# A change to a kernel

A Trainium2 kernel in raw Bass. Each change is traced through the code before it is run; then its result is given, and at the end why.

## The inputs

From the reference program:

~~~python
D_MODEL = 1024
BATCH = 1
SEQ = 128
DEPTH = 2
DEC_BATCH = 1
DEC_SEQ = 512
PAST_LEN = 128
GRID_W = 64
HEAD_DIM = 64
A_HEADS = 8
A_KV_HEADS = 2
B_HEADS = 8
NA_ROWS = 8
NA_COLS = 16
Q_BLOCK = 128
ROPE_THETA = 10000.0
D_INNER = 2 * D_MODEL
SSD_HEAD_DIM = 64
SSD_HEADS = D_INNER // SSD_HEAD_DIM
SSD_GROUPS = 4
SSD_STATE = 128
SSD_CONV = 5
SSD_CHUNK = 128
D_FF = 2816
N_MOD = 9
N_ATTN_LAYERS = (DEPTH + 1) // 2
N_SSD_LAYERS = DEPTH // 2
EPS = 1e-6
A_Q = A_HEADS * HEAD_DIM
A_KV = A_KV_HEADS * HEAD_DIM
B_W = B_HEADS * HEAD_DIM
ATTN_IN = A_Q + 2 * A_KV + 3 * B_W
ATTN_OUT = A_Q + B_W
SSD_BC = SSD_GROUPS * SSD_STATE
SSD_CONV_DIM = D_INNER + 2 * SSD_BC
SSD_IN = D_INNER + SSD_CONV_DIM + 2 * SSD_HEADS
kernel_name = "hybrid_flow_gqa_natten_ssd_macaron"
~~~

The reference program's inputs, by name, type and shape:

~~~text
x_prompt: float32 [1, 128, 1024]
x_sample: float32 [1, 512, 1024]
cache_attn_k: float32 [1, 1, 128, 2, 64]
cache_attn_v: float32 [1, 1, 128, 2, 64]
cache_na_k: float32 [1, 1, 128, 8, 64]
cache_na_v: float32 [1, 1, 128, 8, 64]
state_ssd_fwd: float32 [1, 1, 32, 64, 128]
state_ssd_bwd: float32 [1, 1, 32, 64, 128]
c: float32 [1, 1024]
c_ctx: float32 [1024]
w_mod: float32 [2, 1024, 9216]
b_mod: float32 [2, 9216]
norm_pre: float32 [2, 3, 1024]
norm_post: float32 [2, 3, 1024]
ffn_w_gate: float32 [2, 2, 1024, 2816]
ffn_w_up: float32 [2, 2, 1024, 2816]
ffn_w_down: float32 [2, 2, 2816, 1024]
attn_w_in: float32 [1, 1024, 2304]
attn_w_out: float32 [1, 1024, 1024]
attn_q_norm: float32 [1, 64]
attn_k_norm: float32 [1, 64]
na_rpb: float32 [1, 8, 15, 31]
ssd_w_in: float32 [1, 1024, 5184]
ssd_conv_w: float32 [1, 5, 3072]
ssd_conv_b: float32 [1, 3072]
ssd_dt_bias: float32 [1, 64]
ssd_a_log: float32 [1, 2, 32]
ssd_d: float32 [1, 32]
ssd_norm: float32 [1, 2048]
ssd_w_out: float32 [1, 2048, 1024]
~~~

## The kernel

This version passes the check below. Parts that the changes do not touch are left out, as marked.

~~~python
import concourse.bass as bass
from concourse import mybir
from contextlib import ExitStack
import numpy as np
F32 = mybir.dt.float32
F32R = mybir.dt.float32r
ACT = mybir.ActivationFunctionType
ALU = mybir.AluOpType
AXX = mybir.AxisListType.X
D = 1024
KD = D // 128
CTX, LAT = 128, 512
T = CTX + LAT
# ... lines 14 to 22 left out
HD = 64
# ... lines 24 to 51 left out
def units_of(phases):
# ... lines 53 to 65 left out
    at, freed, tenant, events = 0, {"dve": 0, "act": 0}, {}, 0
    held = None
    for i, u in enumerate(units):
# ... lines 69 to 73 left out
        u.before = [tenant[b] for b in u.banks if b in tenant]
        for b in u.banks:
            tenant[b] = u
# ... lines 77 to 91 left out
        self.eng, self.sem, self.n = eng, sem, 0
# ... lines 93 to 101 left out
    if j == 0:
        return (0, 1)
    return ((0,) if j < BLK - 1 else ()) if second else (1,)
STATES = [(c, j, g, w) for c, (j, second) in enumerate(CHUNKS) for g in range(GROUPS) for w in state_dirs(j, second)]
class Job:
    def __init__(self, i, kind, t, b):
        self.i, self.kind, self.t, self.b = i, kind, t, b
        na = kind in ("nc", "nl")
        self.tq, self.tk, self.to = (6 + t, 10 + t, 4 + t) if na else (t, 4, t)
        self.n = {"gc": CTX, "nc": CTX, "gl": T, "nl": 2 * WIN + CTX}[kind]
        self.tiles = [(h, j) for h in range(2) for j in range(self.n // 128)]
        self.groups = [self.tiles[q:q + 4] for q in range(0, len(self.tiles), 4)]
WIN = 128
WINDOW = (0, 8, 24, 32)
def attention_jobs():
    kinds = [("gl", t, b) for t in range(4) for b in range(4)] + [("gc", t, 0) for t in range(4)]
# ... lines 118 to 132 stand in the diff
    units = units_of(phases)
    by_name = {(p.name, p.s): p for p in phases}
    last_sub = subs[-1]
    def units_in(p):
        return units[p.u0:p.u1]
    h_event = {(u.p.name[2], u.p.s, u.n // 2, h): u.event
               for u in units if u.p.name in ("guA", "guB") for h in u.hs}
    mod_at, t = {}, FIRST_MODS
    for u in units:
        if not u.place[0] and u.p.name in ("guA", "guB", "dnA"):
            mod_at[u.u] = list(range(t, min(2 * MT, t + (2 if u.p.name == "dnA" and u.p.s == 0 else 1))))
            t += len(mod_at[u.u])
    jobs = attention_jobs()
    z_units = [u for u in units if u.p.name == "sz"]
    ctx = ExitStack()
    with ctx:
        def sb(name, shape, dt=F32):
            return ctx.enter_context(nc.sbuf_tensor(name, shape, dt))
        def sem(name):
            return ctx.enter_context(nc.semaphore(name))
# ... lines 153 to 176 left out
        def at(name, shape, off, dt=F32):
            return nc.alloc_sbuf_tensor_at(name, shape, dt, offset=A0 + off)
# ... lines 179 to 181 left out
        ft = at("ft", [128, KD, T], 61440)
        sg = at("sg", [128, 2, T], 81920)
        ht = at("ht", [128, T], 87040)
        ssq = ht
        first_products = at("first_products", [128, D], 81920)
        sc = (at("sc0", [128, D], 2 * HB), at("sc1", [128, D], 89600))
        cst = sb("cst", [128, 3 * 128])
        gqk = sb("gqk", [128, 2])
        ident, hones, rotm = cst[:, 0:128], cst[:, 128:256], cst[:, 256:384]
        pt = at("pt", [128, 18, T], 0)
        kc = at("kc", [128, 5, 128], 46080)
        vc = at("vc", [128, 5 * 128], 48640)
        trig = at("trig", [128, 2, LAT], 51200)
        vt = at("vt", [128, BLK, 128], 55296)
        vb = at("vb", [128, 512], 57856)
        vn = at("vn", [128, 8, 512], 59904)
# ... lines 198 to 203 stand in the diff
        def at_m(name, shape, off, dt=F32):
            return nc.alloc_sbuf_tensor_at(name, shape, dt, offset=M0 + off)
        xs = at("xs", [128, XT + BCT, T], 0)
        zb = at("zb", [128, 4, T], 51200)
        pad = at("pad", [128, 2, T + 8], 61440)
        cv = at("cv", [128, 2, T + 4], 66624)
        xdt = at("xdt", [128, 2, 512], 61440)
        xw = at("xw", [128, 512], 65536)
        eb = at("eb", [128, 2, 512], 67584)
        cbt = at("cbt", [128, 2, 512], 71680)
        btok = at("btok", [128, 512], 75776)
        so = at("so", [128, 2, 512], 77824)
        tri = at("tri", [128, 4, 128], 81920)
        dtt = at("dtt", [128, BLK, 64], 83968)
        da = at("da", [128, BLK, 64], 85248)
        wdt = at("wdt", [128, 2, BLK, 32], 86528)
# ... lines 220 to 232 left out
        st = sb("st", [128, 4, 4, 2])
        P = ctx.enter_context(nc.psum_tensor("P", [128, 8, 512], F32))
# ... lines 235 to 264 left out
        g_sum = sem("g_sum")
        g_tot = sem("g_tot")
        g_rt = sem("g_rt")
        g_dg = sem("g_dg")
        g_rb = sem("g_rb")
        attn_in = sem("attn_in")
        at_free = sem("at_free")
        tb_in = [sem("tb_in0"), sem("tb_in1")]
        kv_out = sem("kv_out")
        hq_sq = sem("hq_sq")
        hq_sum = sem("hq_sum")
        hq_log = sem("hq_log")
        hq_root = sem("hq_root")
        hq_norm = sem("hq_norm")
        rot_done = sem("rot_done")
        roped = sem("roped")
# ... lines 281 to 293 stand in the diff
        st_in = sem("st_in")
        sb_spill = sem("sb_spill")
        sb_back = [sem("sb_back3"), sem("sb_back4")]
        st_out = [sem("st_out0"), sem("st_out1")]
        z_out = [sem("z_out%d" % i) for i in range(4)]
        z_back = [sem("z_back0"), sem("z_back1"), sem("z_back2")]
        pad_done = sem("pad_done")
        conv_step = sem("conv_step")
        conv_done = sem("conv_done")
        xs_done = sem("xs_done")
        sp_dve = sem("sp_dve")
        sp_act = sem("sp_act")
        dt_tr = sem("dt_tr")
        da_done = sem("da_done")
        dec_sum = sem("dec_sum")
        dec_exp = sem("dec_exp")
# ... lines 310 to 332 left out
        block = ctx.enter_context(nc.Block())
        def two(ap):
            return ap.rearrange("p (b c) -> p b c", b=2)
        def acc(u):
            return P[:, u.banks[0]:u.banks[0] + 2, 0:C] if len(u.hs) == 2 else P[:, u.banks[0], 0:C]
        def tokens(ap, u):
            return two(ap) if len(u.hs) == 2 else half(ap, u.hs[0])
        def half(ap, h):
            return ap[:, C * h:C * h + C]
        def bc_last(ap, n):
            return ap.rearrange("p (a o) -> p a o", o=1).to_broadcast([ap.shape[0], ap.shape[1], n])
        def bc_mid(ap, n):
            return ap.rearrange("p (o b) -> p o b", o=1).to_broadcast([ap.shape[0], n, ap.shape[1]])
        def chunk(j):
            return slice(128 * j, 128 * j + 128)
        def flat(s):
# ... lines 349 to 359 stand in the diff
            return ap.rearrange("p (c r) -> p r c", r=8)
        def queries(ap, job):
            t0 = CTX + 128 * job.b if job.kind in ("gl", "nl") else 0
            return ap[:, t0:t0 + 128]
        PRE, POST = 0, 1
        def norm_no(kind, s):
            return 2 * s + kind
        def norm_bank(kind, s, h):
            return 6 if kind == POST or (s == 0 and h) else 7
        def norm_scale(kind, s, h):
            return P[:, norm_bank(kind, s, h), 0:C]
        def norm_total(kind, s, h):
            return P[:, norm_bank(kind, s, h), C:C + 3]
        ADDED = {PRE: (2, 4, 6), POST: (1, 2, 3, 4, 5, 6)}
        DIRECT = {PRE: (1, 3, 5, 7), POST: (7,)}
        def added_before(kind, s):
# ... lines 376 to 381 left out
        SIDES = (((0, 0, CTX), (1, CTX, C)), ((1, C, T),))
# ... lines 383 to 392 left out
        def _(sp):
# ... lines 394 to 411 left out
            def attention_inputs(p):
                sp.wait_ge(unit_done, p.u0)
                for dst, src in ((gqk[:, :], d["gqk"]), (kc[:, :, :], d["kc"]),
# ... lines 415 to 420 left out
            def ssd_states(p):
# ... lines 422 to 426 left out
                n_ctx = sum(1 for c, *_ in STATES if c < 3)
# ... lines 428 to 440 left out
            mods_due = sorted(mod_at)
# ... lines 442 to 466 left out
        def _(pool):
# ... lines 468 to 480 left out
            def ssd():
# ... lines 482 to 484 left out
                def decay_operand(i):
                    c, j, g = ITEMS[i]
                    for w in range(2):
                        if i:
                            pool.wait_ge(seg_done, 2 * (i - 1) + w + 1)
                        G.tensor_tensor(rb[:, w, :].rearrange("p (h l) -> p h l", h=GH), bc_mid(tri[:, w, :], GH),
                                        bc_last(da[:, j, 32 * w + GH * g:32 * w + GH * g + GH], 128), ALU.mult).then_inc(rb_done, 1)
                def weighted(c, j, g, w):
# ... lines 493 to 495 left out
                    G.tensor_tensor(xw[:, :].rearrange("p (h q) -> p h q", h=GH),
                                    xtok[:, 512 * g:512 * g + 512].rearrange("p (h q) -> p h q", h=GH),
                                    bc_last(wdt[:, w, j, GH * g:GH * g + GH], HD), ALU.mult).then_inc(xw_done, 1)
                for c, (j, second) in enumerate(CHUNKS):
# ... lines 500 to 502 left out
                    for g in range(GROUPS):
                        if second:
# ... lines 505 to 507 left out
                            for w in range(2):
                                if i:
                                    pool.wait_ge(diag_done, i)
                                G.tensor_tensor(xdt[:, w, :].rearrange("p (h q) -> p h q", h=GH),
                                                xtok[:, 512 * g:512 * g + 512].rearrange("p (h q) -> p h q", h=GH),
                                                bc_last(dtt[:, j, 32 * w + GH * g:32 * w + GH * g + GH], HD),
                                                ALU.mult).then_inc(xdt_done, 1)
                        for w in state_dirs(j, second):
                            weighted(c, j, g, w)
            def window(s, place, s_next):
# ... lines 518 to 522 left out
                if where == "L1" and s_next is not None:
                    for k in SQUARES[0].get(i, ()):
# ... lines 525 to 529 left out
            for u in units:
# ... lines 531 to 533 left out
                if u.place[0] == "F0" and s:
                    for k in SQUARES[1].get(u.place[1], ()):
# ... lines 536 to 541 left out
        def _(act):
            def high(u):
# ... lines 544 to 547 left out
                nc.scalar.copy(wh[:, u.u % SPLITS, 0:n], raw[:, u.u % 2, 0:n]).then_inc(hi_done, 1)
# ... lines 549 to 561 left out
            def post_factor(s, k):
                act.wait_ge(fac_ready, 2 * s + 2)
                act.wait_ge(sq_done[0], KD * norm_no(POST, s) + k + 1)
                for c, t0, t1 in SIDES[0]:
                    ins = nc.scalar.activation(ft[:, k, t0:t1], ft[:, k, t0:t1], ACT.Identity, scale=gp[:, k, c:c + 1])
                ins.then_inc(fac_done, 1)
            def root(kind, s, h):
                act.wait_ge(tot_done[h], norm_no(kind, s) + 1)
                act.wait_ge(consts, 1)
                nc.scalar.activation(r3[:, h, 0, :], norm_total(kind, s, h), ACT.Sqrt, bias=eps[:, 0:1], scale=1.0 / D).then_inc(rt_done[h], 1)
# ... lines 572 to 579 left out
            def window0(s, i, last):
# ... lines 581 to 586 left out
                if s < last_sub:
                    for k in SQUARES[0].get(i, ()):
# ... lines 589 to 591 left out
                    for pair in NORMED[0].get(i, ()):
                        for k in (2 * pair, 2 * pair + 1):
                            shifted(s + 1, 0, k)
            def window1(s, i, last):
# ... lines 596 to 598 left out
                for k in SQUARES[1].get(i, ()):
# ... lines 600 to 602 left out
                for pair in NORMED[1].get(i, ()):
                    for k in (2 * pair, 2 * pair + 1):
                        shifted(s, 1, k)
            def head_square(k):
# ... lines 607 to 609 left out
                nc.scalar.square(sqb[:, k % 2, :], pt[:, k, :]).then_inc(hq_sq, 1)
            def head_root(k):
                r = rsb[:, k % 2, :]
                act.wait_ge(hq_sum, k + 1)
                if k >= 2:
                    act.wait_ge(hq_norm, k - 1)
                nc.scalar.activation(two(r), P[:, 6:8, 0:C], ACT.Ln, bias=eps[:, 0:1], scale=1.0 / HD).then_inc(hq_log, 1)
                act.wait_ge(hq_log, k + 1)
                nc.scalar.activation(r, r, ACT.Exp, scale=-0.5).then_inc(hq_root, 1)
            def prepare(i):
                if i == 0:
                    head_square(0)
                if i < 5:
                    head_root(i)
                    if i < 4:
                        head_square(i + 1)
            def load_bias(t):
                act.dma_start(tb[t % 2][:, :], d["bias"][t]).then_inc(tb_in[t % 2], 16)
            def exps(job):
                i, q = job.i, job.i % 4
# ... lines 630 to 636 stand in the diff
            def turn(job):
                i = job.i
                if i >= 2:
                    act.wait_ge(pv_done, i - 1)
# ... lines 641 to 647 stand in the diff
                act.dma_start(d["kv"][:, 0:2, :], pt[:, 4:6, 0:CTX]).then_inc(kv_out, 16)
                act.dma_start(d["kv"][:, 2:10, :], pt[:, 10:18, 0:CTX]).then_inc(kv_out, 16)
                load_bias(0)
                for f in range(4):
                    act.wait_ge(v_tr, f + 1)
                    nc.scalar.copy(vn[:, :, 128 * f:128 * f + 128], flat(f).rearrange("p (b c) -> p b c", b=8)).then_inc(v_cp, 1)
                act.wait_ge(v_tr, 5)
# ... lines 655 to 667 stand in the diff
                A(em[0:64, 0, 0:T], rb[0:64, 0, 0:T], ACT.Exp).then_inc(sp_act, 1)
                act.wait_ge(sp_dve, 2)
                A(rb[0:64, 1, 0:T], em[0:64, 1, 0:T], ACT.Ln).then_inc(sp_act, 1)
                act.wait_ge(ssd_in, 48)
                A(arow, arow, ACT.Exp).then_inc(sp_act, 1)
                act.wait_ge(dec_sum, 1)
                nc.scalar.copy(rt[0:64, :], flat(0)[0:64, 0:T]).then_inc(dec_exp, 1)
                A(wdt[:, :, :, :], P[:, 2, 0:320].rearrange("p (w j h) -> p w j h", w=2, j=BLK), ACT.Exp).then_inc(dec_exp, 1)
                A(cd[:, :, :], P[:, 3, 0:320].rearrange("p (j h) -> p j h", j=BLK), ACT.Exp).then_inc(dec_exp, 1)
                def decays(i):
                    for w in range(2):
                        act.wait_ge(seg_done, 2 * i + w + 1)
                        if i:
                            act.wait_ge(diag_done, i)
                        A(em[:, w, :], P[:, 2 * w:2 * w + 2, :].rearrange("p b c -> p (b c)"), ACT.Exp).then_inc(e_done, 1)
                for c, (j, second) in enumerate(CHUNKS):
                    for k in range(5):
                        act.wait_ge(prep_tr, 5 * c + k + 1)
                        if c:
                            if k < 4:
                                act.wait_ge(xw_done, sum(1 for x in STATES if x[0] < c))
                                act.wait_ge(xdt_done, 2 * sum(1 for x in ITEMS if x[0] < c)) if c > 3 else None
                            else:
                                act.wait_ge(s_sum, sum(1 for x in STATES if x[0] < c))
                        dst = xtok[:, 512 * k:512 * k + 512] if k < 4 else btok[:, :]
                        nc.scalar.copy(dst, P[:, 6 + k % 2, :]).then_inc(prep_cp, 1)
# ... lines 694 to 714 left out
                nc.scalar.activation(r5[:, 0, :], P[:, 7, 256:256 + BLK], ACT.Sqrt, bias=eps[:, 0:1], scale=1.0 / (128 * ZT)).then_inc(g_rt, 1)
                for f in range(ZT):
                    act.wait_ge(y_norm, f + 1)
                    nc.scalar.copy((xh if f < KD else yh)[:, f % KD, :], xs[:, f, :]).then_inc(y_high, 1)
# ... lines 719 to 731 left out
            for u in units:
# ... lines 733 to 755 left out
                elif p.name == "sx":
# ... lines 757 to 759 left out
                    nc.scalar.copy(pad[:, b, 2:2 + CTX], acc(u)[:, 0, 0:CTX])
                    nc.scalar.copy(pad[:, b, CTX + 6:C + 6], acc(u)[:, 0, CTX:C])
                    nc.scalar.copy(pad[:, b, C + 6:T + 6], acc(u)[:, 1, :]).then_inc(pad_done, 1)
# ... lines 763 to 766 left out
                    nc.scalar.activation(xs[:, n, 0:CTX], cv[:, b, 0:CTX], ACT.Silu)
                    nc.scalar.activation(xs[:, n, CTX:T], cv[:, b, CTX + 4:T + 4], ACT.Silu).then_inc(xs_done, 1)
# ... lines 769 to 784 left out
        def _(dve):
# ... lines 786 to 795 left out
            def spread(kind, s, h):
# ... lines 797 to 799 left out
                V.tensor_tensor(dg[:, h, :, :], bc_mid(ident, 3), bc_last(r3[:, h, 1, :], 128), ALU.mult).then_inc(dg_done[h], 1)
            def update(s, h, pair):
                dve.wait_ge(rb_ready[h], norm_no(POST, s) + 1)
                k = 2 * pair
                scale = norm_scale(POST, s, h)
                f2 = ft[:, k:k + 2, C * h:C * h + C]
                if h == 0:
                    dve.wait_ge(fac_done, KD * s + k + 2)
                    me(V.tensor_tensor(f2, f2, bc_mid(scale, 2), ALU.mult))
                else:
                    for j in (k, k + 1):
                        me(V.scalar_tensor_tensor(half(ft[:, j, :], h), half(ft[:, j, :], h), gp[:, j, 1:2], scale,
                                                  ALU.mult, ALU.mult))
# ... lines 813 to 815 left out
            def normed(s, h, k):
                dve.wait_ge(rb_ready[h], norm_no(PRE, s) + 1)
                for c, t0, t1 in SIDES[h]:
                    ins = V.scalar_tensor_tensor(ft[:, k, t0:t1], x[:, k, t0:t1], ga[:, k, c:c + 1],
                                                 norm_scale(PRE, s, h)[:, t0 - C * h:t1 - C * h], ALU.mult, ALU.mult)
# ... lines 821 to 827 left out
            def window0(s, i):
                if i == 0:
                    spread(POST, s, 0)
                for pair in UPDATE[0].get(i, ()):
                    update(s, 0, pair)
                if s < last_sub:
                    if i == PRE_SCALE[0]:
                        spread(PRE, s + 1, 0)
                    for pair in NORMED[0].get(i, ()):
# ... lines 837 to 841 left out
            def window1(s, i):
# ... lines 843 to 846 left out
                for pair in UPDATE[1].get(i, ()):
# ... lines 848 to 850 left out
                for pair in NORMED[1].get(i, ()):
# ... lines 852 to 856 left out
            def mod_tile(t):
# ... lines 858 to 862 left out
                for c in range(2):
                    V.scalar_tensor_tensor(products if c == 0 else w, w, 1.0, sc[c][:, :], ALU.mult, ALU.mult,
                                           accum_out=mod[:, t, c:c + 1]).then_inc(mod_mac, 1)
            def head_norm(k):
                dve.wait_ge(attn_in, 16 * 4)
                dve.wait_ge(hq_root, k + 1)
                V.scalar_tensor_tensor(pt[:, k, :], pt[:, k, :], gqk[:, k // 4:k // 4 + 1], rsb[:, k % 2, :],
                                       ALU.mult, ALU.mult).then_inc(hq_norm, 1)
            def rope(k):
                dve.wait_ge(rot_done, k + 1)
                dve.wait_ge(hq_norm, k + 1)
                V.tensor_tensor(turned[:, :], P[:, 6, :], trig[:, 1, :], ALU.mult).then_inc(at_free, 1)
                me(V.tensor_tensor(pt[:, k, CTX:T], pt[:, k, CTX:T], trig[:, 0, :], ALU.mult))
                me.wait()
                dve.wait_ge(at_free, k + 1)
                V.tensor_tensor(pt[:, k, CTX:T], pt[:, k, CTX:T], turned[:, :], ALU.add).then_inc(roped, 1)
# ... lines 879 to 882 left out
                if i < 5:
                    head_norm(i)
                if i == 6:
                    dve.wait_ge(va_tr, 1)
                    V.tensor_copy(vt[:, :, :], flat(3)[:, 0:T].rearrange("p (b c) -> p b c", b=BLK)).then_inc(at_free, 1)
            def front(job):
                i, q = job.i, job.i % 4
                mx, nm = st[:, 0, q, :], st[:, 1, q, :]
                dve.wait_ge(qk_done, i + 1)
                if job.kind == "nl":
                    w = (0, 1, 1, 2)[job.b]
                    dve.wait_ge(tb_in[job.t % 2], 16 * (job.t // 2 + 1))
                    table = tb[job.t % 2].rearrange("p (h w c) -> p h w c", h=2, w=3)[:, :, w, :]
                    me(V.tensor_tensor(score(job)[:, :, 0:2 * WIN], score(job)[:, :, 0:2 * WIN], table, ALU.add))
                    me.wait()
# ... lines 898 to 931 stand in the diff
                neg, ln = rb[0:64, 0, 0:T], rb[0:64, 1, 0:T]
                dve.wait_ge(freed["dve"], u_dt.freed)
                me(V.tensor_scalar(m, v, 0.0, None, ALU.max))
                me(V.tensor_scalar(neg, v, -1.0, None, ALU.mult))
                me.wait()
                V.tensor_tensor(neg, neg, v, ALU.min).then_inc(sp_dve, 1)
                dve.wait_ge(sp_act, 1)
                V.tensor_scalar(u, e, 1.0, None, ALU.add).then_inc(sp_dve, 1)
                dve.wait_ge(sp_dve, 2)
                me(V.tensor_scalar(neg, u, -1.0, 1e-30, ALU.add, ALU.max))
                me.wait()
                me(V.tensor_scalar(v, neg, 1e-30, None, ALU.is_equal))
                me(V.reciprocal(neg, neg))
                me.wait()
                dve.wait_ge(sp_act, 2)
                me(V.tensor_tensor(neg, neg, ln, ALU.mult))
# ... lines 948 to 950 left out
                me(V.tensor_tensor(neg, neg, e, ALU.mult))
# ... lines 952 to 959 left out
                V.scalar_tensor_tensor(da[:, :, :], dtt[:, :, :], -1.0, bc_mid(arow, BLK), ALU.mult, ALU.mult).then_inc(da_done, 1)
                dve.wait_ge(dec_exp, 3)
                for w in range(2):
                    ins = V.tensor_tensor(wdt[:, w, :, :], wdt[:, w, :, :], dtt[:, :, 32 * w:32 * w + 32], ALU.mult)
                ins.then_inc(wdt_done, 1)
                dve.wait_ge(st_in, 32)
                def take_state(c, j, g, w):
                    n = STATES.index((c, j, g, w))
                    cols = slice(512 * g, 512 * g + 512)
# ... lines 969 to 976 left out
                    decay = bc_last(cd[:, j, 32 * w + GH * g:32 * w + GH * g + GH], HD)
                    if w == 0:
                        src = dst = sf[:, cols]
                    else:
                        src, dst = sbw[:, (4 - j) % 2, cols], sbw[:, (5 - j) % 2, cols]
# ... lines 982 to 985 left out
                    me(V.tensor_tensor(heads(dst), heads(src), decay, ALU.mult))
                    me.wait()
                    V.tensor_tensor(dst, dst, P[:, 7, :], ALU.add).then_inc(s_done, 1)
                for c, (j, second) in enumerate(CHUNKS):
# ... lines 990 to 996 left out
                    for w in range(2):
                        V.tensor_tensor(cbt[:, w, :].rearrange("p (g l) -> p g l", g=GROUPS),
                                        P[:, 7, :].rearrange("p (g l) -> p g l", g=GROUPS),
                                        bc_mid(tri[:, w, :], GROUPS), ALU.mult).then_inc(cbt_done, 1)
                    dve.wait_ge(cbt_done, 2 * (c - 2))
                    for g in range(GROUPS):
                        i = ITEMS.index((c, j, g))
                        for w in range(2):
                            dve.wait_ge(e_done, 2 * i + w + 1)
                            m3 = em[:, w, :].rearrange("p (h l) -> p h l", h=GH)
                            V.tensor_tensor(m3, m3, bc_mid(cbt[:, w, 128 * g:128 * g + 128], GH), ALU.mult).then_inc(m_done, 1)
                        if j:
                            for w in range(2):
                                n = 2 * (i - GROUPS) + w
                                dve.wait_ge(eb_done, n + 1)
                                V.tensor_tensor(eb[:, w, :], eb[:, w, :], P[:, 5, :], ALU.mult).then_inc(offm_done, 1)
# ... lines 1013 to 1016 left out
                        me(V.tensor_tensor(y, y, bc_last(dvec[:, 4 * g:4 * g + 4], 128), ALU.mult))
# ... lines 1018 to 1026 left out
                for f in range(ZT):
                    i = f // 2
                    dve.wait_ge(z_back[i % 3], 16 * (i // 3 + 1))
                    V.tensor_tensor(xs[:, f, :], xs[:, f, :], zin[:, i % 3, f % 2, :], ALU.mult).then_inc(gated, 1)
# ... lines 1031 to 1033 left out
                V.tensor_tensor(rs[:, :].rearrange("p (b c) -> p b c", b=BLK), bc_mid(ident, BLK),
                                bc_last(r5[:, 1, :], 128), ALU.mult).then_inc(g_dg, 1)
                dve.wait_ge(g_rb, 1)
                scale = flat(3)[:, 0:T]
                dve.wait_ge(gated, ZT)
                dve.wait_ge(g_sq, ZT)
                for f in range(ZT + 1):
                    if f < ZT:
                        V.scalar_tensor_tensor(xs[:, f, :], xs[:, f, :], gvec[:, f:f + 1], scale, ALU.mult, ALU.mult).then_inc(y_norm, 1)
# ... lines 1043 to 1056 left out
            def pre_factor(s):
                m0 = SHIFT[s]
                with_bias(m0, 2 * KD)
                V.scalar_tensor_tensor(ga[:, :, :], mod[:, m0 + KD:m0 + 2 * KD, :], 1.0, npre[:, s, :, :],
                                       ALU.add, ALU.mult).then_inc(fac_ready, 1)
            def post_factor(s):
                m0 = SHIFT[s] + 2 * KD
                with_bias(m0, KD)
                V.scalar_tensor_tensor(gp[:, :, :], mod[:, m0:m0 + KD, :], 1.0 if s % 3 == 1 else 0.5, npost[:, s, :, :],
                                       ALU.mult, ALU.mult).then_inc(fac_ready, 1)
# ... lines 1067 to 1076 left out
            for u in units:
# ... lines 1078 to 1102 left out
                if p.name in ("guA", "guB"):
                    if n % 2:
# ... lines 1105 to 1109 left out
                        V.tensor_tensor(t, acc(u), tokens(sg[:, e % 2, :], u), ALU.mult).then_inc(freed["dve"], 2 * len(u.hs))
# ... lines 1111 to 1114 left out
                elif p.name == "ain":
                    if n < 6:
                        ins = V.tensor_copy(tokens(pt[:, n, :], u), acc(u))
                    else:
                        factor = HD ** -0.5 if n < 10 else 1.0
                        turned_grid = grid_columns(pt[:, n, CTX:T])
                        if u.hs[0] == 0:
                            V.tensor_scalar(pt[:, n, 0:CTX], P[:, u.banks[0], 0:CTX], factor, None, ALU.mult)
                            ins = V.tensor_scalar(turned_grid[:, 0:3, :], grid(P[:, u.banks[0], CTX:C]), factor, None, ALU.mult)
                        if u.hs[-1] == 1:
                            ins = V.tensor_scalar(turned_grid[:, 3:8, :], grid(P[:, u.banks[-1], 0:C]), factor, None, ALU.mult)
# ... lines 1126 to 1130 left out
                elif p.name == "sx":
# ... lines 1132 to 1134 left out
                    for k in range(5):
                        src = pad[:, b, k:k + T + 4]
                        if k == 0:
                            V.tensor_scalar(cv[:, b, :], src, w[:, 0:1], w[:, 5:6], ALU.mult, ALU.add).then_inc(freed["dve"], 2)
                            dve.wait_ge(freed["dve"], u.freed)
                        else:
                            ins = V.scalar_tensor_tensor(cv[:, b, :], src, w[:, k:k + 1], cv[:, b, :], ALU.mult, ALU.add)
# ... lines 1142 to 1148 left out
                for t in mod_at.get(u.u, ()):
# ... lines 1150 to 1157 left out
        def _(pe):
# ... lines 1159 to 1165 left out
            def total(kind, s, h, k):
                first = k == DIRECT[kind][0]
                if k == KD - 1:
                    pe.wait_ge(ssq_add[h], added_before(kind, s) + len(ADDED[kind]))
                    sq_total(kind, s, h, 0, first, False)
# ... lines 1171 to 1173 left out
                else:
                    sq_total(kind, s, h, k, first, False).then_inc(sq_sum[h], 1)
            def spread(kind, s, h):
                scale = norm_scale(kind, s, h)
                pe.wait_ge(dg_done[h], norm_no(kind, s) + 1)
                nc.tensor.matmul(scale[:, 0:256], ones[:, :], dg[:, h, 0:2, :].rearrange("p b c -> p (b c)"), start=True, stop=True)
                nc.tensor.matmul(scale[:, 256:C], ones[:, :], dg[:, h, 2, 64:128], start=True, stop=True).then_inc(rb_ready[h], 1)
# ... lines 1181 to 1199 left out
            def unit(u):
                p, s = u.p, u.p.s
                rh, rl = {"dnA": (hh, hl), "dnB": (hh, hl), "soutB": (yh, yl)}.get(p.name, (xh, xl))
                for v in u.before:
                    pe.wait_ge(freed[v.p.freer], v.freed)
                pe.wait_ge(lo_done, u.u + 1)
                for k in range(p.nk):
# ... lines 1207 to 1211 left out
                    if p.name == "aout" and u.n == 0:
                        pe.wait_ge(o_done, 1 + max(job.i for job in jobs if job.to == k))
                    if p.name == "soutA" and u.n == 0:
                        pe.wait_ge(y_split, k + 1)
                    if p.name == "soutB" and u.n == 0:
                        pe.wait_ge(y_split, KD + k + 1)
                    for tenth in range(10):
                        if min(p.nk - 1, tenth * p.nk // 10) == k:
                            if p.name == "ain" and not u.place[0]:
                                prepare(u.n - AHEAD, tenth, s)
                            if u.place[0] == "L1":
                                window0(s, (u.place[1], tenth))
                            if u.place[0] == "F0" and s:
                                window1(s, (u.place[1], tenth))
                    for w, m in ((wh, rh), (wh, rl), (wl, rh)):
                        for i, h in enumerate(u.hs):
                            ins = nc.tensor.matmul(P[:, u.banks[i], 0:C], w[:, u.u % SPLITS, k * 128:(k + 1) * 128],
                                                   m[:, k, C * h:C * h + C],
# ... lines 1230 to 1277 stand in the diff
                        if job.kind == "gc":
                            v = vt[:, 0, cols]
                        elif job.kind == "nc":
                            v = vb[:, own]
                        elif j == m - 1:
                            v = vc[:, cache]
# ... lines 1284 to 1292 stand in the diff
                for f in range(4):
                    for b in range(4):
                        for r in range(2):
                            k0 = CTX + 8 * WINDOW[b] + WIN * r
                            c = 128 * (2 * b + r)
                            ins = nc.tensor.transpose(flat(f)[:, c:c + 128], pt[:, 14 + f, k0:k0 + WIN], ident)
                    ins.then_inc(v_tr, 1)
                pe.wait_ge(v_cp, 3)
                for f in range(4):
# ... lines 1302 to 1316 stand in the diff
                    nc.tensor.matmul(P[:, 6, :], rotm, pt[:, i - 1, CTX:T], start=True, stop=True).then_inc(rot_done, 1)
                if tenth == 5 and i < 5:
                    if i:
                        pe.wait_ge(at_free, i)
                    else:
                        pe.wait_ge(xn_ready[1], KD * (s + 1))
                    pe.wait_ge(hq_sq, i + 1)
                    for b in range(2):
                        ins = nc.tensor.matmul(P[:, 6 + b, 0:C], hones, sqb[:, i % 2, b * C:(b + 1) * C], start=True, stop=True)
                    ins.then_inc(hq_sum, 1)
                if tenth == 0 and i == 6:
                    pe.wait_ge(at_free, 5)
                    for b in range(BLK):
                        ins = nc.tensor.transpose(flat(3)[:, 128 * b:128 * b + 128], pt[:, 5, 128 * b:128 * b + 128], ident)
                    ins.then_inc(va_tr, 1)
            def ssd(u_dt):
# ... lines 1333 to 1336 left out
                for j in range(BLK):
                    ins = nc.tensor.transpose(P[:, 7, 64 * j:64 * j + 64], dtr[0:64, chunk(j)], ident[0:64, 0:64])
# ... lines 1339 to 1363 left out
                for c, (j, second) in enumerate(CHUNKS):
                    for k in range(5):
                        if k >= 2:
                            pe.wait_ge(prep_cp, 5 * c + k - 1)
                        elif c:
                            pe.wait_ge(s_done, sum(1 for x in STATES if x[0] < c))
# ... lines 1370 to 1372 left out
                        for q in range(4):
                            ins = nc.tensor.transpose(P[:, 6 + k % 2, 128 * q:128 * q + 128], xs[:, 4 * k + q, chunk(j)], ident)
# ... lines 1375 to 1388 left out
                    for g in range(GROUPS):
                        i = ITEMS.index((c, j, g))
                        for w in range(2):
                            if j:
# ... lines 1393 to 1401 left out
                                for h in range(GH):
                                    k = 32 * w + GH * g + h
                                    ins = mm(P[64 * (h % 2):64 * (h % 2) + 64, 6, 128 * (h // 2):128 * (h // 2) + 128],
                                             ident[0:64, k:k + 1].to_broadcast([64, 64]), rt[0:64, chunk(j)], start=True, stop=True)
# ... lines 1406 to 1455 left out
def rotary_tables():
    t = np.arange(LAT, dtype=np.int32)
# ... lines 1458 to 1462 left out
def neighbourhood_tables(rpb):
    r, c = np.arange(8), np.arange(16)
    out = np.full((HEADS, 16, 8, 3, 32, 8), NEG, np.float32)
    for w, (q0, k0) in enumerate(((0, 0), (16, 8), (48, 32))):
        first = np.clip(q0 + c - 8, 0, 48)
        for i in range(16):
            for j in range(32):
                if first[i] <= k0 + j < first[i] + 16:
# ... lines 1471 to 1473 left out
def kernel(**inp):
# ... lines 1475 to 1483 left out
    I = {k: np.asarray(v) for k, v in inp.items()}
# ... lines 1485 to 1503 left out
    pair = lambda a: a.reshape(2, 4, HD, -1).transpose(1, 0, 2, 3).reshape(8 * HD, -1)
# ... lines 1505 to 1507 left out
    put("kc", np.concatenate([I["cache_attn_k"].reshape(128, 128), I["cache_na_k"].reshape(128, 512)], 1).T.reshape(5, 128, 128).transpose(1, 0, 2))
# ... lines 1509 to 1522 left out
    put("svec", np.concatenate([per_tile(np.repeat(I["ssd_d"][0], HD)), per_tile(I["ssd_norm"][0]),
# ... lines 1524 to 1532 left out
    d["kv"] = nc.dram_tensor("kv_d", (128, 10, CTX), F32, kind="ExternalOutput").ap()
# ... lines 1534 to 1537 left out
    kv = r["kv_d"].transpose(1, 0, 2).reshape(10 * 128, CTX).T
    cut = lambda a, h: a.reshape(1, 1, CTX, h, HD)
    out = (y[None, :CTX], y[None, CTX:], cut(kv[:, 0:128], 2), cut(kv[:, 128:256], 2), cut(kv[:, 256:768], 8),
           cut(kv[:, 768:1280], 8))
    return out + tuple(r["s_ctx_d"][w].T.reshape(1, 1, 32, HD, 128) for w in range(2))
SUBS = (0, 1, 2, 3, 4, 5)
~~~

## The check

Each version is built for the chip and then run in the instruction-level simulator with its race detector on. The run must end, and the outputs must be finite and agree with the reference within bounds. A version can fail by a data race, a semaphore race, a deadlock, NaN or inf, wrong values, a read of memory that it has not written, or a refusal by the build. The simulator fills memory that was never written with NaN and refuses most reads of bytes that still belong to an earlier tile.

## Change 1, to the kernel above

~~~diff
--- before.py
+++ after.py
@@ -118,15 +118,10 @@
     for t in range(4):
         kinds += [("nc", t, 0)] + [("nl", t, b) for b in range(4)]
     jobs = [Job(i, *k) for i, k in enumerate(kinds)]
-    n, tenant = 0, {}
+    n = 0
     for job in jobs:
-        job.g0 = n
-        job.before = []
-        for q in range(len(job.groups)):
-            job.before.append(tenant.get(q))
-            tenant[q] = n
-            n += 1
-        job.g1 = n
+        job.g0, job.g1 = n, n + len(job.groups)
+        n = job.g1
     return jobs
 def build(nc, d, subs):
     phases = [p for s in subs for p in phases_of(s)]
@@ -198,6 +193,7 @@
         pb = at("pb", [128, 2, 2, T], 76288)
         sqb = at("sqb", [128, 2, T], 76288)
         rsb = at("rsb", [128, 2, T], 81408)
+        osc = at("osc", [128, 128], 51200)
         ptr = (at("ptr", [128, 2 * T], 86528), nbuf[:, 0:2 * T])
         turned = at("turned", [128, LAT], 86528)
         tb = (mraw[:, :, :].rearrange("p a b -> p (a b)")[:, 0:6 * 256], at("tb", [128, 6 * 256], 35840))
@@ -281,13 +277,15 @@
         va_tr = sem("va_tr")
         v_tr = sem("v_tr")
         v_cp = sem("v_cp")
+        qk_first = sem("qk_first")
         qk_done = sem("qk_done")
         nm_done = sem("nm_done")
         p_done = sem("p_done")
-        pn_done = sem("pn_done")
         tr_done = sem("tr_done")
         ptr_done = sem("ptr_done")
         pv_done = sem("pv_done")
+        o_scaled = sem("o_scaled")
+        o_turned = sem("o_turned")
         o_hi = sem("o_hi")
         o_done = sem("o_done")
         ssd_in = sem("ssd_in")
@@ -349,11 +347,14 @@
             return P[:, 2 * s:2 * s + 2, :].rearrange("p b c -> p (b c)")
         def score(job):
             if job.kind == "gl":
-                return P[:, 0:4, :].rearrange("p (a b) c -> p a (b c)", a=2)[:, :, 0:T]
+                c = 2 * T * (job.i % 2)
+                return P[:, 0:5, :].rearrange("p b c -> p (b c)")[:, c:c + 2 * T].rearrange("p (h c) -> p h c", h=2)
             b = 2 * (job.i % 2)
             return P[:, b:b + 2, 0:job.n]
-        def out_bank(job):
-            return 7 if job.kind == "gl" else 6 + job.i % 2
+        def head_order(job):
+            return (1, 0) if job.kind == "gl" and job.i % 2 == 0 else (0, 1)
+        def turn_bank(g):
+            return 5 + g % 2
         def grid(ap):
             return ap.rearrange("p (r c) -> p r c", c=64)
         def grid_columns(ap):
@@ -630,7 +631,7 @@
                 act.wait_ge(nm_done, i + 1)
                 if i >= 2:
                     act.wait_ge(tr_done, jobs[i - 2].g1)
-                for h in range(2):
+                for h in head_order(job):
                     nc.scalar.activation(pb[:, i % 2, h, 0:job.n], score(job)[:, h, :], ACT.Exp, bias=st[:, 1, q, h:h + 1],
                                          scale=1.0 if job.kind[0] == "n" else HD ** -0.5,
                                          accum_out=st[:, 2, q, h:h + 1]).then_inc(p_done, 1)
@@ -641,7 +642,7 @@
                 for q, group in enumerate(job.groups):
                     act.wait_ge(tr_done, job.g0 + q + 1)
                     n = 128 * len(group)
-                    nc.scalar.copy(ptr[i % 2][:, 512 * q:512 * q + n], P[:, 4 + q, 0:n]).then_inc(ptr_done, 1)
+                    nc.scalar.copy(ptr[i % 2][:, 512 * q:512 * q + n], P[:, turn_bank(job.g0 + q), 0:n]).then_inc(ptr_done, 1)
             def attention(p):
                 act.wait_ge(hq_norm, 5)
                 act.wait_ge(freed["dve"], units[p.u1 - 1].freed)
@@ -655,13 +656,14 @@
                 nc.scalar.copy(vb[:, :], P[:, 4, :]).then_inc(v_cp, 1)
                 act.wait_ge(kv_out, 32)
                 load_bias(1)
-                for i in range(len(jobs) + 1):
-                    if i < len(jobs):
-                        exps(jobs[i])
-                        if jobs[i].kind == "nl" and jobs[i].b == 3 and jobs[i].t < 2:
-                            load_bias(jobs[i].t + 2)
-                    if i:
-                        turn(jobs[i - 1])
+                for n in range(-1, len(jobs)):
+                    if n >= 0:
+                        turn(jobs[n])
+                    if n + 1 < len(jobs):
+                        nxt = jobs[n + 1]
+                        exps(nxt)
+                        if nxt.kind == "nl" and nxt.b == 3 and nxt.t < 2:
+                            load_bias(nxt.t + 2)
             def ssd():
                 A = nc.scalar.activation
                 act.wait_ge(sp_dve, 1)
@@ -898,34 +900,41 @@
                 me(V.reduce_max(mx, score(job), AXX))
                 me.wait()
                 V.tensor_scalar(nm, mx, -1.0 if job.kind[0] == "n" else -HD ** -0.5, None, ALU.mult).then_inc(nm_done, 1)
-            def shares(job):
+            def one_over(job):
                 i, q = job.i, job.i % 4
                 dve.wait_ge(p_done, 2 * i + 2)
                 me(V.reciprocal(st[:, 3, q, :], st[:, 2, q, :]))
+            def scale(job):
+                i, q = job.i, job.i % 4
                 me.wait()
-                for h in range(2):
-                    p = pb[:, i % 2, h, 0:job.n]
-                    V.tensor_scalar(p, p, st[:, 3, q, h:h + 1], None, ALU.mult).then_inc(pn_done, 1)
+                dve.wait_ge(pv_done, i + 1)
+                V.tensor_tensor(osc[:, :].rearrange("p (h c) -> p h c", h=2), P[:, 7, 0:128].rearrange("p (h c) -> p h c", h=2),
+                                bc_last(st[:, 3, q, :], HD), ALU.mult).then_inc(o_scaled, 1)
             def take(job):
                 i = job.i
-                o = P[:, out_bank(job), 0:128]
+                o = P[:, 7, 128:256]
                 if job.kind == "nl":
                     o = o.rearrange("p (c r) -> p r c", r=8)
                     hi, lo = [grid(m[:, job.to, CTX:T])[:, :, 16 * job.b:16 * job.b + 16] for m in (xh, xl)]
                 else:
                     hi, lo = [queries(m[:, job.to, :], job) for m in (xh, xl)]
-                dve.wait_ge(pv_done, i + 1)
+                dve.wait_ge(o_turned, i + 1)
                 V.tensor_copy(hi, o).then_inc(o_hi, 1)
                 dve.wait_ge(o_hi, i + 1)
                 V.tensor_tensor(lo, o, hi.bitcast(F32), ALU.subtract).then_inc(o_done, 1)
             def attention(p):
-                for i in range(len(jobs) + 2):
-                    if 1 <= i <= len(jobs):
-                        shares(jobs[i - 1])
-                    if i < len(jobs):
-                        front(jobs[i])
-                    if i >= 2:
-                        take(jobs[i - 2])
+                near = 1 + sum(1 for job in jobs if job.kind == "gl")
+                for n in range(-1, len(jobs) + 1):
+                    if n >= 1:
+                        scale(jobs[n - 1])
+                    if n + 1 < near:
+                        front(jobs[n + 1])
+                    if n >= 1:
+                        take(jobs[n - 1])
+                    if near <= n + 2 < len(jobs):
+                        front(jobs[n + 2])
+                    if 0 <= n < len(jobs):
+                        one_over(jobs[n])
                 dve.wait_ge(kv_out, 32)
             def ssd(u_dt):
                 v, m, e, u = dtr[0:64, :], rs[0:64, :], em[0:64, 0, 0:T], em[0:64, 1, 0:T]
@@ -1230,48 +1239,75 @@
                                                    start=(k == 0 and w is wh and m is rh),
                                                    stop=(k == p.nk - 1 and w is wl))
                 ins.then_inc(unit_done, 1)
-            def scores_of(job):
+            def pieces(job, h):
+                base = 2 * T * (job.i % 2) + T * h
+                edges = sorted({0, LAT, T} | {512 * b - base for b in range(6) if 0 < 512 * b - base < T} | ({384} if base == 0 else set()))
+                out = []
+                for a, b in zip(edges, edges[1:]):
+                    rows = slice(64 * h, 64 * h + 64)
+                    keys = kc[rows, 0, a - LAT:b - LAT] if a >= LAT else pt[rows, job.tk, CTX + a:CTX + b]
+                    out.append(((base + a) // 512, slice(a, b), keys))
+                return out
+            def is_first(job, h, piece):
+                bank, cols, keys = piece
+                if job.i % 2 == 0:
+                    return cols.stop <= 384
+                return cols.start >= (256 if h == 0 else 128) and not (h == 1 and cols.start >= LAT)
+            def global_scores(job, first):
+                both = [[(h, x) for x in pieces(job, h) if is_first(job, h, x) == first] for h in range(2)]
+                for n in range(max(len(both[0]), len(both[1]))):
+                    for mine in both:
+                        if n < len(mine):
+                            h, (bank, cols, keys) = mine[n]
+                            ins = nc.tensor.matmul(score(job)[:, h, cols], queries(pt[64 * h:64 * h + 64, job.tq, :], job), keys,
+                                                   start=True, stop=True)
+                return ins
+            def scores_first(job):
                 i = job.i
                 if job.kind == "gl":
-                    pe.wait_ge(v_cp, 2)
-                    if i:
-                        pe.wait_ge(p_done, 2 * i)
-                else:
-                    pe.wait_ge(p_done, max(2 * (i - 1), 32))
+                    if i < 2:
+                        pe.wait_ge(v_cp, (2, 5)[i])
+                    else:
+                        pe.wait_ge(p_done, 2 * (i - 1))
+                    global_scores(job, True).then_inc(qk_first, 1)
+                    return
+                pe.wait_ge(p_done, 2 * (i - 1))
                 halves = [slice(64 * h, 64 * h + 64) for h in range(2)]
                 if job.kind in ("gc", "nc"):
                     for h, rows in enumerate(halves):
                         ins = nc.tensor.matmul(score(job)[:, h, :], queries(pt[rows, job.tq, :], job), pt[rows, job.tk, 0:CTX], start=True, stop=True)
                 else:
-                    n = LAT if job.kind == "gl" else 2 * WIN
+                    n = 2 * WIN
                     for h, rows in enumerate(halves):
-                        keys = pt[rows, job.tk, CTX:T]
-                        if job.kind == "nl":
-                            keys = keys[:, 8 * WINDOW[job.b]:8 * WINDOW[job.b] + 2 * WIN]
+                        keys = pt[rows, job.tk, CTX + 8 * WINDOW[job.b]:CTX + 8 * WINDOW[job.b] + n]
                         nc.tensor.matmul(score(job)[:, h, 0:n], queries(pt[rows, job.tq, :], job), keys, start=True, stop=True)
                     for h, rows in enumerate(halves):
                         ins = nc.tensor.matmul(score(job)[:, h, n:n + CTX], queries(pt[rows, job.tq, :], job),
-                                               kc[rows, 0 if job.kind == "gl" else 1 + job.t, :], start=True, stop=True)
+                                               kc[rows, 1 + job.t, :], start=True, stop=True)
                 ins.then_inc(qk_done, 1)
+            def scores_rest(job):
+                if job.i:
+                    pe.wait_ge(p_done, 2 * (job.i - 1) + 1)
+                pe.wait_ge(qk_first, job.i + 1)
+                global_scores(job, False).then_inc(qk_done, 1)
             def turn(job):
                 i = job.i
+                pe.wait_ge(p_done, 2 * i + 2)
                 for q, group in enumerate(job.groups):
-                    if job.before[q] is None:
-                        pe.wait_ge(v_cp, 5)
-                    else:
-                        pe.wait_ge(ptr_done, job.before[q] + 1)
-                    pe.wait_ge(pn_done, 2 * i + group[-1][0] + 1)
+                    g = job.g0 + q
+                    if g >= 2:
+                        pe.wait_ge(ptr_done, g - 1)
                     for c, (h, j) in enumerate(group):
-                        ins = nc.tensor.transpose(P[:, 4 + q, 128 * c:128 * c + 128], pb[:, i % 2, h, 128 * j:128 * j + 128], ident)
+                        ins = nc.tensor.transpose(P[:, turn_bank(g), 128 * c:128 * c + 128], pb[:, i % 2, h, 128 * j:128 * j + 128], ident)
                     ins.then_inc(tr_done, 1)
             def weigh(job):
                 i = job.i
                 pe.wait_ge(ptr_done, job.g1)
                 if i >= 1:
-                    pe.wait_ge(o_done, i if job.kind == "gl" else i - 1)
+                    pe.wait_ge(o_done, i)
                 m = job.n // 128
-                for j in range(m):
-                    for h in range(2):
+                for h in range(2):
+                    for j in range(m):
                         cols = slice(64 * h, 64 * h + 64)
                         cache = slice(64 * h, 64 * h + 64) if job.kind == "gl" else slice(128 * (1 + job.t) + 64 * h, 128 * (1 + job.t) + 64 * h + 64)
                         own = slice(128 * job.t + 64 * h, 128 * job.t + 64 * h + 64)
@@ -1284,9 +1320,11 @@
                         else:
                             v = vt[:, 1 + j, cols] if job.kind == "gl" else vn[:, 2 * job.b + j, own]
                         c = 128 * (m * h + j)
-                        ins = nc.tensor.matmul(P[64 * h:64 * h + 64, out_bank(job), 0:128], v, ptr[i % 2][:, c:c + 128],
-                                               start=(j == 0), stop=(j == m - 1))
+                        ins = nc.tensor.matmul(P[:, 7, 64 * h:64 * h + 64], ptr[i % 2][:, c:c + 128], v, start=(j == 0), stop=(j == m - 1))
                 ins.then_inc(pv_done, 1)
+            def turn_back(job):
+                pe.wait_ge(o_scaled, job.i + 1)
+                nc.tensor.transpose(P[:, 7, 128:256], osc[:, :], ident).then_inc(o_turned, 1)
             def attention(p):
                 pe.wait_ge(freed["dve"], units[p.u1 - 1].freed)
                 pe.wait_ge(at_free, 6)
@@ -1302,15 +1340,18 @@
                     ins = nc.tensor.transpose(P[:, 4, 128 * f:128 * f + 128], pt[:, 14 + f, 0:CTX], ident)
                 ins.then_inc(v_tr, 1)
                 pe.wait_ge(roped, 5)
-                for i in range(len(jobs) + 2):
-                    if i < len(jobs) and (jobs[i].kind == "gl" or jobs[i - 1].kind == "gl"):
-                        scores_of(jobs[i])
-                    if i + 1 < len(jobs) and jobs[i].kind != "gl":
-                        scores_of(jobs[i + 1])
-                    if i >= 2:
-                        weigh(jobs[i - 2])
-                    if 1 <= i <= len(jobs):
-                        turn(jobs[i - 1])
+                scores_first(jobs[0])
+                for n in range(-1, len(jobs) + 1):
+                    if n + 1 < len(jobs) and jobs[n + 1].kind == "gl":
+                        scores_rest(jobs[n + 1])
+                    if 0 <= n < len(jobs):
+                        turn(jobs[n])
+                    if n >= 1:
+                        turn_back(jobs[n - 1])
+                    if n + 2 < len(jobs):
+                        scores_first(jobs[n + 2])
+                    if 0 <= n < len(jobs):
+                        weigh(jobs[n])
             def prepare(i, tenth, s):
                 if tenth == 0 and 1 <= i <= 5:
                     pe.wait_ge(hq_norm, i)
~~~

### Trace

1. Hunks in order.
   - `attention_jobs`: only `g0`/`g1` are kept; `before` is gone.
   - New buffer `osc`, 512 B at A0+51200.
   - Semaphores: `qk_first`, `o_scaled`, `o_turned` added, `pn_done` removed.
   - `score` for gl packs two jobs into banks 0–4; `head_order` and `turn_bank` (banks 5, 6) are new.
   - ACT: head order, copy bank, loop order.
   - DVE: `shares` becomes `one_over` and `scale`; `take` reads P[:,7,128:256]; new loop.
   - PE: `pieces`, `scores_first`/`scores_rest`, `turn`, transposed `weigh`, `turn_back`, new loop.

2. Score geometry, T=640. An even gl job has h0 at 0–639 (banks 0, 1) and h1 at 640–1279 (banks 1, 2). An odd one has h0 at 1280–1919 (banks 2, 3) and h1 at 1920–2559 (banks 3, 4).
   - Edges: even h0 0/384/512/640, even h1 0/384/512/640, odd h0 0/256/512/640, odd h1 0/128/512/640.
   - Each piece stays in one bank and never straddles LAT, so `kc[rows, 0, a-LAT:b-LAT]` stays in 0:128.
   - Even first: h0 0–384 (bank 0), h1 0–384 (bank 1). Even rest: h0 384–512 (bank 0), h1 384–512 (bank 2), h0 512–640 (bank 1), h1 512–640 (bank 2).
   - Odd first: h0 256–512 (bank 3), h1 128–512 (bank 4), h0 512–640 (bank 3). Odd rest: h0 0–256 (bank 2), h1 0–128 (bank 3), h1 512–640 (bank 4).
   - All columns are written once.

3. Do two row tiles meet in one bank? The Trainium skill's PSUM page says TensorE writes from different row tiles into one bank collide unless synchronised. Heads use rows 0–63 and 64–127. Inside each list above, h0 and h1 never share a bank. Between lists they do: even bank 1 (first h1, rest h0) and odd bank 3 (first h0, rest h1). `pe.wait_ge(qk_first, job.i + 1)` stands between them. Bank 2 passes from even h1 to the next job's h0 only after an exponential has read it.

4. Do PE writes meet readers of the neighbouring job?
   - `scores_first(i)` waits `p_done` 2(i-1), which is both exponentials of i-2. It writes banks 0, 1 or 3, 4, and job i-1 occupies 2–4 or 0–2 respectively.
   - `scores_rest(i)` waits 2(i-1)+1, the first exponential of i-1. For odd i, job i-1 runs h1 first (`head_order` gives (1, 0)), leaving h0 in banks 0, 1 against writes to 2, 3, 4. For even i, job i-1 has finished h0 and leaves h1 in banks 3, 4 against writes to 0, 1, 2.
   - DVE `front(i)` then reads job i's banks; the remaining ACT read is in banks 0, 1 against 2–4, or 3, 4 against 0–2. Disjoint.

5. Transition. Jobs 0–15 are gl, 16–19 gc, 40 in all. PE trip n=14 issues `scores_rest(15)` before `scores_first(16)`, so `qk_done` reads 16 and then 17. Job 16 uses banks 0, 1 after `p_done` 30, beside job 15 in 2–4; job 17 uses banks 2, 3 after 32. `near` is 17: `front(n+1)` covers 0–16, and `front(n+2)` starts with 17 at n=15. None is skipped or doubled.

6. The prologue lost `pe.wait_ge(v_cp, 5)` in `turn`. `scores_first(0)` waits 2, covering flat(0) and flat(1), banks 0–3; its rest writes 0–2. `scores_first(1)` at n=-1 waits 5 before writing banks 3, 4, and `turn(0)` comes after it on the same queue. The old contents of banks 5, 6, 7 are therefore copied out before reuse.

7. Transpose banks. A gl job has 10 tiles in groups of 4, 4, 2. Group g uses bank 5+g%2 and waits `ptr_done` g-1, the copy of group g-2. g=0 and 1 need only step 6. ACT copies from the same `turn_bank(job.g0 + q)`. Order on `pb`: PE waits `p_done` 2i+2, and `exps` of i waits `tr_done` of job i-2. `ptr[i%2]` is reused after `pv_done` i-1, the weigh of i-2.

8. `weigh`: lhsT is `ptr` [128 keys, 128 queries], rhs is `v` [128 keys, 64], out is [128 queries, 64] at column 64h of bank 7. With start=True clearing the whole bank's bits, would head 1 spoil head 0? The loop is now h outside and j inside, so head 0 has finished accumulating. `turn_back` also clears the bits, but data stays and no group is open. The transpose puts 64h+d on partitions and queries on columns, as `take` expects. Tile index m*h+j still matches the `ptr` columns. Scaling after the product gives the same softmax, since the division is per query row.

9. Bank 7 ordering: `scale(i)` waits `pv_done` i+1; `turn_back` waits `o_scaled`; `take` waits `o_turned`; `weigh(i)` waits `o_done` i. PE and DVE alternate strictly. `scale` has one PSUM input and one SBUF input (`st`), legal on VectorE.

10. `osc` shares bytes with `trig[:, 0, :]`. The last trig reader is the DVE rope, whose `me.wait()` and `roped` precede the scores. `osc` is rewritten by `scale(i)` after `take(i-1)` saw `o_turned` i, so PE has read it. `turned` under `ptr[0]` is likewise finished through `roped` 5. Neither overlap stays live.

11. `st` slots: `one_over(i)` waits `p_done` 2i+2, and `scale` runs `me.wait()` before reading the reciprocal. With four slots and `front` at most two ahead, job i-4 is finished: its `one_over` is a `me` op, and `front(i)`'s `me.wait()` precedes `nm_done`, which lets ACT rewrite st[:,2].

12. Deadlock by hand.
   - n=-1: PE rest(0), first(1); DVE front(0); ACT exps(0).
   - n=0: PE rest(1) needs `p_done` 1, turn(0) needs 2; ACT turn(0) supplies `ptr_done`; DVE front(1), one_over(0); PE first(2) needs 2, weigh(0).
   - n=15: PE turn(15), turn_back(14), first(17) on `p_done` 32; DVE scale(14), front(16), take(14), front(17). `scale` precedes the wait PE needs, and first(17) does not wait for take(14).
   - n=39, 40: PE turn(39), turn_back(38), weigh(39), then turn_back(39); DVE scale(39), take(39). `o_done` reaches 40.
   - Bias prefetch for t+2 follows `exps` of the b=3 job, long before any `front` needs it.

13. After attention, `aout` waits `o_done` per k. ACT's last copies from banks 5, 6 were awaited by weigh(39), and all exponentials by turn(39). Only take(39) still reads, in bank 7. The norm banks are 6 and 7; the unit bank list is left out. That is also where old job 39 kept its output.

14. Builder matters: the total semaphore count is not printed; two more net is small. The name `scale` inside `_(dve)` is shadowed only by function locals.

15. Weighing: no fault was found. The riskiest new access is PE writing shared bank 2 while the neighbour's exponential is still running; `pe.wait_ge(p_done, 2 * (job.i - 1) + 1)` together with `head_order` closes it, and the `qk_first` wait closes the row-tile conflict. The forecast is a pass.

Verdict before the run: it passes the check (chance of passing: 88 in 100).

### Result

The version passed the check. It also gave the right result on a Trainium2 chip.

## Why change 1 passed

A near version failed with a data race:

~~~text
RaceCondition: Single-core race (core 0)
WRITE(osc_67) without proper synchronization with prior op READ(pb_64) which is PE instruction #4211, but this WRITE is only synchronized with PE instructions through #4206.
Prior Instruction I-16044 :  PE Matmult wait:S[ptr_done]>=2 out=[dt.float32@P_set+3072:[[4096, 128], [1, 128]]] in=[dt.float32@cst_set:[[384, 128], [1, 128]], dt.float32@pb_64_set+1280:[[2560, 128], [1, 128]]] start_tensor_calc=True stop_tensor_calc=True is_transpose=True tile_size=(128, 128) tile_position=(0, 0) 
[cut]
~~~

From that version to this one:

~~~diff
--- before.py
+++ after.py
@@ -194,5 +194,5 @@
         sqb = at("sqb", [128, 2, T], 76288)
         rsb = at("rsb", [128, 2, T], 81408)
-        osc = at("osc", [128, 128], 81408)
+        osc = at("osc", [128, 128], 51200)
         ptr = (at("ptr", [128, 2 * T], 86528), nbuf[:, 0:2 * T])
         turned = at("turned", [128, LAT], 86528)
~~~

The easiest place to break is the new buffer `osc`, which DVE writes in `scale` while PE is already one job ahead. `scale(0)` waits only for `pv_done` 1, the end of `weigh(0)`. PE then goes on to `turn(1)`, which reads `pb[:, 1, ...]`, and nothing makes `scale(0)` wait for that.

In the near version `osc` sat at 81408. `pb` starts at 76288, so that is element (81408 − 76288) / 4 = 1280: the first 128 columns of `pb[:, 1, 0, :]`. The message names this pair: a transpose reading `pb_64_set+1280` into `P_set+3072` (bank 6) under `ptr_done>=2`. That is group g=3, the first of job 1, since `turn_bank(3)` is 6 and `turn` waits `ptr_done` g−1 = 2. The write to `osc` was ordered only through PE #4206, the read is #4211.

At 51200 `osc` takes bytes 51200 to 51712, part of `trig[:, 0, :]`. Among the attention tiles printed at the same base no other covers them: `vc` ends at 51200 and `vt` starts at 55296. The printed reads of `trig` are in `rope` on DVE, followed by `me.wait()` and `roped`, and PE waits `roped` 5 before the first score. Rewrites of `osc` follow `take`'s `dve.wait_ge(o_turned, i + 1)`.

The rule, that overlapping bytes need synchronization between two engines when one of them writes, is in the message and the architecture page.

The trace in hindsight. The forecast was right. Step 10 decided it: it placed `osc` on `trig[:, 0, :]`, found the last reader in `rope`, and ordered rewrites through `o_turned`. It did not note that `scale(i)` runs unordered beside `turn(i+1)`, which is why the address matters. Steps 3 and 4 recount correctly: even bank 1 and odd bank 3 are the only banks both heads share within a job, separated by `qk_first`. Step 13 leaned on an unprinted unit bank list and step 14 on an unprinted semaphore total; the pass settles both for the check, and the chip run gave the right result too.

To carry over. When a change adds a scratch buffer at a hand-picked offset in a pipelined kernel, compute its byte range against every tile at the same base, and for each overlap find the wait that orders the other engine's accesses, including those for the next job already under way.
